# A change to a kernel

A Trainium2 kernel in raw Bass. Each change is traced through the code before it is run; then its result is given, and at the end why.

## The inputs

From the reference program:

~~~python
D_MODEL = 1024
BATCH = 1
SEQ = 512
DEPTH = 1
NSA_HEADS = 8
NSA_KV_GROUPS = 2
NSA_HPG = NSA_HEADS // NSA_KV_GROUPS
NSA_HEAD_DIM = 64
N_NSA_BRANCH = 3
CMP_LEN = 32
CMP_STRIDE = 16
CMP_HIDDEN = 128
SLC_LEN = 64
SLC_TOPK = 16
WINDOW = 512
Q_BLOCK = 128
FORCE_SCORE = 1.0e4
GLA_HEADS = 4
GLA_DK = 64
GLA_DV = 128
GLA_GATE_RANK = 16
GLA_GATE_TAU = 16.0
GLA_CHUNK = 64
ROPE_THETA = 500000.0
ROPE_DIM = NSA_HEAD_DIM // 4
D_FF = (8 * D_MODEL + 3 * 256 - 1) // (3 * 256) * 256
EPS = 1e-6
NEG_INF = -1e30
NSA_Q_COLS = NSA_HEADS * NSA_HEAD_DIM
NSA_KV_COLS = N_NSA_BRANCH * 2 * NSA_KV_GROUPS * NSA_HEAD_DIM
NSA_GATE_COLS = NSA_HEADS * N_NSA_BRANCH
GLA_QK_COLS = GLA_HEADS * GLA_DK
GLA_V_COLS = GLA_HEADS * GLA_DV
MERGE_COLS = 2 * D_MODEL
IN_COLS = NSA_Q_COLS + NSA_KV_COLS + NSA_GATE_COLS + 2 * GLA_QK_COLS + 2 * GLA_V_COLS + GLA_GATE_RANK + MERGE_COLS
DEPTH_2 = 4
N_MIXERS = 3
N_MLA_LAYERS = (DEPTH_2 + 2) // 3
N_SWA_LAYERS = (DEPTH_2 + 1) // 3
def setup_inputs(seed=0):
    out = dict(first_inputs(seed))
    for name, value in second_inputs(seed + 1).items():
        if name != "x":
            out[name + "_2"] = value
    return out
def setup_inputs(seed=0):
    import zlib
    import numpy as np
    out = dict(_drawn_inputs(seed))
    spreads = {}
    factors = {'norm_mix': 3.541,
     'cmp_pe_k': 8.0,
     'cmp_pe_v': 3.364,
     'gla_gate_b': 3.56,
     'gla_norm': 7.549,
     'norm_ffn': 4.023,
     'norm_final': 2.828,
     'mla_q_norm_2': 8.0,
     'mla_kv_norm_2': 8.0,
     'swa_sinks_2': 8.0}
    for name, (base, spread) in spreads.items():
        noise = np.random.default_rng([zlib.crc32(name.encode()), seed]).standard_normal(out[name].shape)
        drawn = base * np.exp(spread * noise) if base else spread * noise
        out[name] = jnp.asarray(drawn.astype(out[name].dtype))
    for name, factor in factors.items():
        out[name] = (out[name] * factor).astype(out[name].dtype)
    return out
~~~

## The kernel

This version passes the check below. Parts that the changes do not touch are left out, as marked.

~~~python
import numpy as np
import concourse.bass as bass
from concourse import mybir
from contextlib import ExitStack
F = mybir.dt.float32
R = mybir.dt.float32r
B16 = mybir.dt.bfloat16
I32 = mybir.dt.int32
ALU = mybir.AluOpType
ACT = mybir.ActivationFunctionType
AX = mybir.AxisListType
mult, add, sub = ALU.mult, ALU.add, ALU.subtract
T = 512
D = 1024
NT = 4
# ... lines 16 to 21 stand in the diff
C_ID, C_MASK, C_NROPE, C_MROPE, C_SEL, C_FOX, C_GLA, C_DIST, C_END = 0, 128, 256, 320, 448, 464, 468, 1492, 1748
ALL = slice(None)
LEVELS = (256, 128, 64, 32, 16, 8, 4, 2, 1)
# ... lines 25 to 30 stand in the diff
CHUNKS = ((0, 6), (6, 6), (12, 6), (18, 4))
PAIRS = 3
BANDS = [(j, i) for j in range(NT) for i in (j, j + 1) if i < NT]
def tile(i):
    return slice(128 * i, 128 * i + 128)
def half(h):
    return slice(64 * (h % 2), 64 * (h % 2) + 64)
# ... lines 38 to 47 left out
class Signal:
    def __init__(self, sem, by=1):
        self.sem, self.by, self.n, self.values, self.counted = sem, by, 0, {}, False
    def next(self, *key):
        self.n += self.by
        if key and not self.counted:
            self.values[key] = self.n
        return (self.sem, self.by)
    def now(self):
        return (self.sem, self.n)
    def at(self, *key):
        return (self.sem, self.values[key] if self.counted else self.values.get(key, 0))
class Engine:
    def __init__(self, raw):
        self.raw, self.seen = raw, {}
    def wait_ge(self, *events):
        for sem, value in events:
            if value > self.seen.get(sem.name, 0):
                self.raw.wait_ge(sem, value)
                self.seen[sem.name] = value
def paced_steps(n, jobs, slots, score, value, after=lambda p: [], gates=False):
# ... lines 69 to 72 left out
        for kind, x in these:
# ... lines 74 to 88 left out
    for p in range(n):
        steps.append(("turn", p))
        if p + 1 < n:
            steps.append(("norm", p + 1))
# ... lines 93 to 108 left out
def program(nc, A, out):
    top = ExitStack()
    with top:
        names = {}
        def signal(name, by=1):
            return Signal(top.enter_context(nc.semaphore(name)), by)
        def alloc(cm, name, shape, dt=F, side="left"):
            names[name] = names.get(name, 0) + 1
            return cm.enter_context(nc.sbuf_tensor(f"{name}_{names[name]}", shape, dt, side=side))
# ... lines 118 to 122 left out
        GB = alloc(top, "GB", [128, 2, D], side="right")
        ST = alloc(top, "ST", [128, NT, 24], side="right")
        CST = alloc(top, "CST", [128, C_GLA], side="right")
        PS = [top.enter_context(nc.psum_tensor(f"PS{i}", [128, 512], F)) for i in range(8)]
        IDN = CST[:, C_ID:C_ID + 128]
# ... lines 128 to 133 stand in the diff
            H0 = alloc(cm, "H", [128, 2, D])
            LR, GW2 = alloc(cm, "LR", [16, T]), alloc(cm, "W2", [16, 256])
            WARM, ONES, ROW = alloc(cm, "warm", [128, T], B16), alloc(cm, "ones", [128, 128]), alloc(cm, "row", [128, D])
        with ExitStack() as cm:
            OB, OA = splits(cm, "OB", [128, 4, T]), splits(cm, "OA", [128, 4, T])
            with ExitStack() as c1:
                QR, QT = alloc(c1, "QR", [128, 4, T]), alloc(c1, "QT", [128, 4, T])
                KV = alloc(c1, "KV", [128, NT, T])
                KS = [alloc(c1, "KS", [128, T]) for _ in range(2)]
# ... lines 143 to 145 left out
                with ExitStack() as c2:
# ... lines 147 to 154 left out
                    GC, S, Z, EX, T1 = (new(n, [128, T])[:, :] for n in ("C", "S", "Z", "EX", "T1"))
                    DG = new("DG", [128, 2, NT, 128])[:, :, :, :]
                    PF = [alloc(c2, "PF", [32, 128]) for _ in range(2)]
                    CW2 = [alloc(c2, "W2", [128, 64]) for _ in range(2)]
                    HR, tn = [alloc(c2, "HR", [128, 128]) for _ in range(2)], alloc(c2, "tn", [128, 2, 64])
# ... lines 160 to 163 left out
                    with ExitStack() as c3:
                        KX = [splits(c3, "KX", [128, 560]) for _ in range(2)]
                        KF = alloc(c3, "KF", [128, 560])
                        KF8 = KF.rearrange("p (r q) -> p r q", r=8)
                n_att = attention(c1)
# ... lines 169 to 186 left out
        with ExitStack() as cm:
            FS = splits(cm, "FS", [128, 7, PAIRS, 256])
            HT = [t.rearrange("p f q t -> p (f q t)")[:, 0:4 * T].rearrange("p (f t) -> p f t", t=T) for t in FS]
            SG = [alloc(cm, "sg", [128, T]) for _ in range(2)]
            HF, SF = (alloc(cm, n, [128, 4, 256]) for n in ("hf", "sf"))
            WP, W13 = alloc(cm, "WP", [128, PAIRS, 2, D]), alloc(cm, "W13", [128, PAIRS, 2, T])
            W4 = alloc(cm, "W4", [128, PAIRS, T])
            H2 = WP[:, 0, :, :]
        with ExitStack() as cm:
            CQ, CK = splits(cm, "CQ", [128, 3, T]), splits(cm, "CK", [128, 2, T])
            m_GT = alloc(cm, "GT", [128, 8, T])
            m_QT, m_KT = alloc(cm, "QT", [128, T]), alloc(cm, "KT", [128, T])
            QRT, KRT = alloc(cm, "QRT", [128, 8, T]), alloc(cm, "KRT", [128, T])
            m_V = alloc(cm, "V", [128, NT, D])
# ... lines 201 to 208 left out
            m_att = attention(cm)
        with ExitStack() as cm:
            s_QT, s_KT = alloc(cm, "QT", [128, 8, T]), alloc(cm, "KT", [128, 4, T])
            s_V, s_GT = alloc(cm, "V", [128, NT, 256]), alloc(cm, "GT", [128, 8, T])
            SB = [alloc(cm, "SB", [128, 2, T]) for _ in range(2)]
            s_P = [[alloc(cm, "P", [128, 2, T]) for _ in range(2)] for _ in range(2)]
            s_PT = [alloc(cm, "PT", [128, 7, 128]) for _ in range(2)]
            s_sm = [alloc(cm, "sm", [128, 20]) for _ in range(2)]
            SK, DIST = alloc(cm, "SK", [128, 16]), alloc(cm, "DIST", [128, 256])
        with ExitStack() as cm:
            f_QT, f_KT = alloc(cm, "QT", [128, 8, T]), alloc(cm, "KT", [128, 8, T])
            f_V, f_GT = alloc(cm, "V", [128, NT, D]), alloc(cm, "GT", [128, 8, T])
            CB, CX = alloc(cm, "CB", [96, 2, T], B16), alloc(cm, "CX", [128, 8, 2, T], B16)
# ... lines 222 to 228 stand in the diff
        gla_steps = [("scan", 0)]
        beside = {0: ["gv0", "gv1", "gv2", "gv3", "q0", "q1", "q2", "q3", "qr kv0", "kv1"],
                  1: ["kv2", "kv3", "qt ck", "kt cv", "m0", "ck0 ck8", "cv0 cv8", "ca m1", "cb m2", "m3 co"]}
        for dp in range(2):
            for li in range(10):
                gla_steps.append(("level", (dp, li)))
                gla_steps += [("job", name) for name in beside[dp][li].split()]
                if (dp, li) in ((1, 0), (1, 1)):
                    gla_steps.append(("turned" if li else "normed", 0))
# ... lines 238 to 243 left out
        mla_steps = paced_steps(
            8, ["g4", "g5", "v1", "g6", "g7"], [2, 0, 1, 0, 0, 0, 0, 1, 1],
            lambda p: [[("need", "g4")], [("prep", 1), ("norm", 0), ("need", "g5")]][p] if p < 2 else [], lambda p: [("need", f"v{p // 4}")],
# ... lines 247 to 251 left out
        for f in range(2, 8):
            fox_jobs += [f"q{f}", f"k{f}", f"g{f - 2}"] + (["v1"] if f == 5 else [])
        fox_steps = paced_steps(8, fox_jobs + ["g6", "g7"], [5, 3, 3, 4, 3, 3, 0, 1, 1], lambda p: [("need", f"q{p}"), ("need", f"k{p}")] + [("need", "q2")] * (p == 1),
                               lambda p: [("need", f"v{p // 4}")], gates=True)
        cst_in = signal("cst_in", 16)
        x_loaded, x_again = ([signal(f"{n}{i}", 16) for i in range(NT)] for n in ("x_loaded", "x_again"))
        gain_in = [signal(f"gain_in{j}", 16) for j in range(2)]
        raw_in = [signal(f"raw_in{i}", 16) for i in range(RAW_SLOTS)]
        weight_hi, weight_lo = signal("weight_hi"), signal("weight_lo")
        weight_used = signal("weight_used")
        psum_full = signal("psum_full")
        scores_full, turned_full, values_full = signal("scores_full"), signal("turned_full"), signal("values_full")
        by_act, by_dve, by_pool = signal("by_act"), signal("by_dve"), signal("by_pool")
        gla_in = [signal(f"gla_in{j}", 16) for j in range(4)]
        cmp_in = [signal(f"cmp_in{j}", 16) for j in range(2)]
        mask_in, sink_in, bias_in = signal("mask_in", 16), signal("sink_in", 16), signal("bias_in", 16)
        pair_in = [signal(f"pair_in{q}", 16) for q in range(PAIRS)]
        norm_in = [signal(f"norm_in{j}", 16) for j in range(2)]
# ... lines 270 to 280 stand in the diff
                return W13[:, q, :, :].rearrange("p a n -> p (a n)")
            if kind in ("even", "odd"):
                return WP[:, q, ("even", "odd").index(kind), :]
            if kind == "fours":
                return W4[:, 2 * q:min(2 * q + 2, PAIRS), :].rearrange("p a n -> p (a n)")
            return Wr[ring[i] % RAW_SLOTS][:, :]
        def split_ready(i):
            kind, c, q = homes[i]
            if kind == "odd":
                return pair_in[q].at(c)
            if kind == "ring":
                return raw_in[ring[i] % RAW_SLOTS].at(i)
# ... lines 293 to 295 left out
        def tensor(raw):
            e = Engine(raw)
            pe = raw
            idle, tenants = list(range(6)), {b: [] for b in range(8)}
            count = [0]
            def take(key):
                b = idle.pop(0)
                bank[key] = PS[b]
                return b
            def done(signal, *key):
                if not signal.counted:
                    due[signal, key] = min(count[0] + AHEAD + (key[:2] == ("swa", 1)) + 2 * (key == ("fu", 21)), len(used) + W_SLOTS)
                return signal.next(*key)
# ... lines 309 to 313 left out
            def weight(srcs, n, home=("ring", 0, 0)):
                i = count[0]
# ... lines 316 to 335 left out
            def proj_T(key, src, rhs, ready, *readers):
                i, n, kts = columns(src)
                b = take(key)
                e.wait_ge(weight_lo.at(i), *free(b), *ready)
                for a in range(kts):
                    ins = mm3(PS[b][0:n, :], part(i, a, n), pair(rhs, ALL, a, ALL), a == 0, a == kts - 1)
                ins.then_inc(*done(psum_full, *key))
                used[i] = psum_full.now()
                give(b, *readers)
            def first_T(s, products):
                ws = [(columns(src), take(key)) for key, src, _ in products]
                for h in range(2):
                    c = slice(256 * h, 256 * h + 256)
                    for f, (((i, n, kts), b), (key, _, _)) in enumerate(zip(ws, products)):
                        if h == 0 and f in (1, len(ws) - 1):
                            turn_tile(before[s], 2 if f == 1 else 3)
                        e.wait_ge(weight_lo.at(i), *free(b), normed(before[s], 2 * h + 1))
                        for a in range(kts):
                            ins = mm3(PS[b][0:n, c], part(i, a, n), pair(XT, ALL, a, c), a == 0, a == kts - 1)
                        if h:
                            ins.then_inc(*done(psum_full, *key))
# ... lines 357 to 359 left out
            def first_N(s, key, src, n, reader):
# ... lines 361 to 365 left out
                for h in range(2):
                    for f, (i, a1, k) in enumerate(ws):
                        if h == 0 and f in (1, len(ws) - 1):
                            turn_tile(before[s], 2 if f == 1 else 3)
                        for t in (2 * h, 2 * h + 1):
                            e.wait_ge(weight_lo.at(i), *free(bs[t]), normed(before[s], t))
                            for a in range(k):
                                ins = mm3(PS[bs[t]][:, 0:n], pair(XT, ALL, a1 + a, tile(t)), part(i, a, n), a1 + a == 0, a1 + a == a0 - 1)
                            if a1 + k == a0:
                                ins.then_inc(*done(psum_full, *key, t))
                                if t == 3:
                                    used[i] = psum_full.now()
                            elif t == 3:
                                ins.then_inc(*weight_used.next())
# ... lines 380 to 382 left out
            def rows_part(key, bs, i, a1, k, kts, n, lhs, ready):
                for t in range(NT):
                    e.wait_ge(weight_lo.at(i), *free(bs[t]), *ready(t))
                    for a in range(k):
                        ins = mm3(PS[bs[t]][:, 0:n], pair(lhs, ALL, a1 + a, tile(t)), part(i, a, n), a1 + a == 0, a1 + a == kts - 1)
                    if a1 + k == kts:
                        ins.then_inc(*done(psum_full, *key, t))
                        if t == NT - 1:
                            used[i] = psum_full.now()
                    elif t == NT - 1:
                        ins.then_inc(*weight_used.next())
# ... lines 394 to 402 left out
            def transposes(b, blocks, key, full):
# ... lines 404 to 406 left out
                ins.then_inc(*done(full, *key))
            def turn_tile(s, i):
                H = rms.get(s)
                src = X[:, i, :] if H is None else H[:, i % 2, :]
                for c in range(2):
                    b = take(("xt", s, i, c))
                    e.wait_ge(by_dve.at("normed", s, i, c), *free(b), cst_in.at("all"))
                    transposes(b, [(src[:, tile(4 * c + j)], 128 * j) for j in range(4)], ("xt", s, i, c), psum_full)
                    give(b, (by_dve, ("xt", s, i, c)))
            def outproj(s, src, lhs, ready, norm=True, turned=True):
# ... lines 417 to 419 left out
                for a in range(kts - tail):
                    w = weight([(src[:, a:a + 1, :], 0)], D)
                    for i in range(NT):
                        for c in range(2):
                            e.wait_ge(weight_lo.at(w), *free(bs[i][c]), *ready(a))
                            ins = mm3(PS[bs[i][c]][:, :], pair(lhs, ALL, a, tile(i)), part(w, 0, D, 512 * c, 512 * c + 512), a == 0, False)
                    ins.then_inc(*weight_used.next())
# ... lines 427 to 429 left out
                for i in range(NT):
                    if i == 0:
                        for c in range(2):
                            for w, a in ws[:ahead]:
                                e.wait_ge(weight_lo.at(w), *free(bs[i][c]), *ready(a))
                                mm3(PS[bs[i][c]][:, :], pair(lhs, ALL, a, tile(i)), part(w, 0, D, 512 * c, 512 * c + 512), a == 0, False)
                    for c in range(2):
                        for w, a in ws[ahead:] if i == 0 else ws:
                            e.wait_ge(weight_lo.at(w), *free(bs[i][c]), *ready(a))
                            ins = mm3(PS[bs[i][c]][:, :], pair(lhs, ALL, a, tile(i)), part(w, 0, D, 512 * c, 512 * c + 512), a == 0, a == kts - 1)
                            if i == NT - 1 and c == 1 and a < kts - 1:
                                ins.then_inc(*weight_used.next())
                                used[w] = weight_used.now()
                        ins.then_inc(*done(psum_full, "y", s, i, c))
                        give(bs[i][c], (by_dve, ("y" if s in ("ffn0", "ffn1", *rms) else "normed", s, i, c)))
                    if norm and turned and i in (1, 2):
                        turn_tile(s, i - 1)
                used[ws[-1][0]] = psum_full.at("y", s, NT - 1, 1)
            def scores(s, p, products, ready):
                bs = {(u, i): take(("score", s, p, u, i)) for i in (1, 2, 3) for u in range(2)}
                places = {(u, i): (bs[u, HOST[i]], c0) for u, i, c0 in SCORES}
                for n, (operands, order) in enumerate(products):
                    last = {(u, HOST[i]): (u, i) for u, i in order} if n == len(products) - 1 else {}
                    for u, i in order:
                        b, c0 = places[u, i]
                        cols = 128 * (i + 1)
                        ends = last.get((u, HOST[i])) == (u, i)
                        e.wait_ge(*free(b), *ready)
                        ins = pe.matmul(PS[b][:, c0:c0 + cols], *operands(u, i, cols), start=n == 0 and i != 0, stop=ends)
                        if ends:
                            ins.then_inc(*done(scores_full, s, p, u, HOST[i]))
# ... lines 461 to 463 left out
            def turn(s, p, Ps):
                P = Ps[p % len(Ps)]
                for g, group in enumerate(TURNS):
                    b = take(("turn", s, p, g))
                    e.wait_ge((by_act if group[0][0] and s != "nsa" else by_dve).at("probs", s, p), *free(b))
                    cols = [(u, i, j) for u, j in group for i in range(j, NT)]
                    transposes(b, [(P[:, u, OFF[i] + 128 * j:OFF[i] + 128 * j + 128], 128 * c) for c, (u, i, j) in enumerate(cols)],
                               (s, p, g), turned_full)
                    give(b, (by_act if g in BY_ACT else by_dve, ("turned", s, p, g)))
            def values(s, p, PT, v, o, start=True, last=None):
                for j, groups in ((0, (0, 1)), (1, (2, 3)), (3, ()), (2, (4,))):
                    e.wait_ge(*[(by_act if g in BY_ACT else by_dve).at("turned", s, p, g) for g in groups])
                    for u in range(2):
                        ins = pe.matmul(o[half(u), 128 * j:512], v(u, j), PT[:, u, PLACE[j]:PLACE[j] + 512 - 128 * j],
# ... lines 478 to 483 stand in the diff
            def busy(n):
                for _ in range(n):
                    pe.matmul(PS[5][:, :], WARM[:, 0:128], WARM[:, :], start=True, stop=True)
            e.wait_ge(by_dve.at("warm"))
            busy(8)
            e.wait_ge(by_dve.at("ones"), row_in.at("all"))
            for c in range(2):
                ins = pe.matmul(PS[6 + c][:, :], ONES[:, :], ROW[:, HALVES[c]], start=True, stop=True)
            ins.then_inc(*done(psum_full, "gain"))
# ... lines 493 to 497 left out
            ws = [weight([(x, 0)], 512) for x, _ in cut(w[:, :, 2344:2856], 512)]
            for f, t in ((0, 0), (ALL, 1), (1, 0), (0, 1), (1, 1), (2, 0), (2, 1), (ALL, 2), (3, 0), (3, 1),
# ... lines 500 to 504 left out
                e.wait_ge(weight_lo.at(i), *free(bs[t]), normed("n0", t))
                for a in range(2):
                    ins = mm3(PS[bs[t]][:, :], pair(XT, ALL, 2 * f + a, tile(t)), part(i, a, 512), f == a == 0, f == 3 and a == 1)
                if f == 3:
                    ins.then_inc(*done(psum_full, "gr", t))
                    if t == 3:
                        used[i] = psum_full.now()
                elif t == 3:
                    ins.then_inc(*weight_used.next())
                    used[i] = weight_used.now()
# ... lines 515 to 521 left out
            for nm, c in (("gq", 0), ("ga", 0), ("ga", 1), ("gk", 0), ("gq", 1), ("gk", 1)):
                if nm == "ga":
                    b = take(("ga", c))
                    e.wait_ge(*free(b), gla_in[0].at("all"), by_act.at("lr"))
                    pe.matmul(PS[b][:, :], GW2[:, tile(c)], LR[:, :], start=True, stop=True).then_inc(*done(psum_full, "ga", c))
# ... lines 527 to 536 left out
            def nsa_job(name):
# ... lines 538 to 567 left out
                elif name in ("ck0", "ck8", "cv0", "cv8"):
# ... lines 569 to 572 left out
                    e.wait_ge(weight_lo.at(i), *free(b), by_dve.at("kx", j))
# ... lines 574 to 576 left out
                    if l0 == 8:
                        ins.then_inc(*done(psum_full, "ch", j))
                        used[i] = psum_full.now()
                        give(b, (by_act, ("ch", j)))
                    else:
                        ins.then_inc(*weight_used.next())
# ... lines 583 to 593 left out
                elif name == "co":
                    for j in range(2):
                        for g in range(2):
# ... lines 597 to 602 left out
                            ins.then_inc(*done(psum_full, "co", j, g))
# ... lines 604 to 616 left out
            for kind, x in gla_steps:
                if kind == "job":
                    nsa_job(x)
                elif kind == "level":
# ... lines 621 to 635 left out
                    for n, (o, l, r) in enumerate(ps):
                        for hh, b in enumerate(bs):
# ... lines 638 to 640 left out
                            if n == len(ps) - 1:
                                ins.then_inc(*done(psum_full, "gl", dp, li, hh))
# ... lines 643 to 645 left out
                elif kind == "sum":
# ... lines 647 to 650 left out
                    for i in range(NT):
# ... lines 652 to 664 left out
                        if i % 2:
                            ins.then_inc(*done(psum_full, "gs", dp, i // 2))
# ... lines 667 to 674 left out
            P, PT, _ = n_att
# ... lines 676 to 682 left out
            for kind, x in nsa_steps:
# ... lines 684 to 689 left out
                elif kind == "score":
                    if c == 0:
# ... lines 692 to 698 left out
                        ins.then_inc(*done(psum_full, "cmp", a))
# ... lines 700 to 724 left out
            def seven(c, f0):
                whole = [(wd[:, f0:f0 + 1, :], 0)]
                A, B, C, E = ([take(("dn", c, x, v)) for v in range(2)] for x in "ABCE")
                def product(bs, v, w, h, j, q, start, stop, again=False):
                    e.wait_ge(weight_lo.at(w), *free(bs[v]), by_dve.at("fs", c, q))
                    f = [t[:, j, q, tile(v)] for t in FS]
                    return mm3(PS[bs[v]][:, :], f, part(w, 0, D, 512 * h, 512 * h + 512), start, stop, again)
                for q in range(PAIRS):
                    w2, w13 = weight(whole, D, ("even", c, q)), weight(whole, D, ("sums", c, q))
                    for bs, w, h, j, x in ((A, w2, 0, 0, "A"), (B, w2, 1, 5, "B"), (C, w13, 0, 4, "C"), (E, w13, 1, 3, "E")):
                        for v in range(2):
                            ins = product(bs, v, w, h, j, q, q == 0, q == PAIRS - 1)
                            if q == PAIRS - 1:
                                ins.then_inc(*done(psum_full, "dn", c, x, v))
                        if h:
                            if q < PAIRS - 1:
                                ins.then_inc(*weight_used.next())
# ... lines 742 to 744 left out
                for q in range(PAIRS):
# ... lines 746 to 748 left out
                    for bs, w, h, j, x, read in ((A, wo, 0, 1, "A2", by_dve.at("dn", c, "A", 1)), (C, wo, 1, 6, "C2", by_dve.at("dn", c, "C", 1)),
                                                 (E, w4, q % 2, 2, "E2", by_dve.at("dn", c, "E", 1))):
                        e.wait_ge(read)
                        for v in range(2):
                            ins = product(bs, v, w, h, j, q, False, q == PAIRS - 1, again=True)
                            if q == PAIRS - 1:
                                ins.then_inc(*done(psum_full, "dn", c, x, v))
                        if h or (x == "E2" and q == PAIRS - 1):
                            if q < PAIRS - 1:
                                ins.then_inc(*weight_used.next())
# ... lines 759 to 777 left out
            def mla(li):
# ... lines 779 to 781 left out
                P, PT, _ = m_att
# ... lines 783 to 845 left out
            for kind, x in swa_steps:
# ... lines 847 to 855 left out
                elif kind == "score":
                    for t in range(2):
                        bs = [take(("score", s, x, u, t)) for u in range(2)]
                        for i in (2 * t, 2 * t + 1):
                            lo = max(0, i - 1)
                            c0 = 256 * (i % 2)
                            for u, b in enumerate(bs):
                                e.wait_ge(*free(b), by_dve.at(s, f"k{x // 4}"), by_act.at(s, f"q{x}"))
                                ins = pe.matmul(PS[b][:, c0 + (128 if i == 0 else 0):c0 + 256], s_QT[half(u), x, tile(i)],
                                                s_KT[half(u), x // 2, 128 * lo:128 * i + 128], start=True, stop=True)
                                if i % 2:
                                    ins.then_inc(*done(scores_full, s, x, u, t))
                        for u, b in enumerate(bs):
                            give(b, (by_dve, ("biased", s, x, u, t)))
                elif kind == "turn":
                    for u in range(2):
                        for g, part_ in enumerate((BANDS[0:4], BANDS[4:7])):
                            b = take(("turn", s, x, u, g))
                            e.wait_ge(by_dve.at("probs", s, x), *free(b))
                            transposes(b, [(s_P[x % 2][u][:, i // 2, 256 * (i % 2) + (128 if i == j else 0):256 * (i % 2) + (256 if i == j else 128)],
                                            128 * n) for n, (j, i) in enumerate(part_)], (s, x, u, g), turned_full)
                            give(b, (by_dve if g else by_act, ("turned", s, x, u, g)))
                elif kind == "value":
                    b = take((s, "o", x))
                    e.wait_ge(by_act.at("turned", s, x, 1, 0), by_dve.at("turned", s, x, 1, 1), *free(b), by_dve.at(s, "v", 3))
                    for i in range(NT):
                        js = [j for j in (i - 1, i) if j >= 0]
                        for j in js:
                            for u in range(2):
                                ins = pe.matmul(PS[b][half(u), tile(i)], s_V[:, j, 64 * (x // 2):64 * (x // 2) + 64],
                                                s_PT[u][:, BANDS.index((j, i)), :], start=j == js[0], stop=j == i)
                    ins.then_inc(*done(values_full, s, x))
                    give(b, (by_dve, (s, "o", x)))
# ... lines 889 to 895 stand in the diff
                f = int(x[1])
                if x == "k1" or x[0] == "q":
                    decay_loads[count[0]] = f - (x == "q1")
                if x[0] == "g":
                    gate(s, f, w[:, :, 3088:4112])
# ... lines 901 to 911 left out
            fox_job("v0")
            for kind, x in fox_steps:
                if kind == "job":
                    fox_job(x)
                elif kind == "score":
# ... lines 917 to 928 stand in the diff
        def scalar(raw):
            e = Engine(raw)
            act = raw
            parts = [0]
            def weights(signal, *key):
                rounded(due[signal, key])
            def rounded(n):
                while parts[0] < min(len(pieces), n):
# ... lines 937 to 941 left out
                    act.copy(Wh[i % W_SLOTS][:, 0:m], raw_of(i)[:, 0:m]).then_inc(*weight_hi.next(i))
                    parts[0] += 1
            def after(signal, *key):
                weights(signal, *key)
                e.wait_ge(signal.at(*key))
            def logs():
                act.preload_act_table_set("natural_log_exp_and_others")
            def gains(s, *rows):
                for j, r in enumerate(rows):
                    act.dma_start(GB[:, j, :], r.rearrange("(o n) -> o n", o=1).broadcast_to([128, D])).then_inc(*gain_in[j].next(s))
# ... lines 952 to 991 left out
                    if turns and i == 3:
                        turned_tile(s, i - 1)
            def high(dst, src, *key):
                act.copy(dst, src).then_inc(*by_act.next(*key))
            def exps(s, p, Ps, sm):
# ... lines 997 to 1005 stand in the diff
                        *by_act.next("exp", s, p, u, i))
            def normalise(s, p, Ps, sm):
                P = Ps[p % len(Ps)]
                e.wait_ge(by_dve.at("sums", s, p))
                for i in range(NT):
                    q = P[:, 1, OFF[i]:OFF[i] + 128 * (i + 1)]
                    act.activation(q, q, ACT.Copy, scale=sm[:, 20 + i:21 + i]).then_inc(*by_act.next("probs", s, p))
            def turned(s, p, PT):
                for g in BY_ACT:
                    u = TURNS[g][0][0]
                    base, n = PLACE[TURNS[g][0][1]], 512
                    after(turned_full, s, p, g)
                    if p:
                        after(values_full, s, p - 1)
                    act.copy(PT[:, u, base:base + n], bank["turn", s, p, g][:, 0:n]).then_inc(*by_act.next("turned", s, p, g))
# ... lines 1021 to 1023 left out
            def gated(s, f):
                after(psum_full, "g", s, 7)
                weights(values_full, s, f)
# ... lines 1027 to 1035 left out
            act.dma_start(X[:, 0, HALVES[0]], x_in[:, 0, HALVES[0]]).then_inc(*x_loaded[0].next("first"))
            e.wait_ge(row_zero.at("all"), by_dve.at("row"))
            act.dma_start(ROW[0:1, :], A["norm_mix"]).then_inc(*row_in.next("all"))
            logs()
            def turned_first(i):
                turned_tile("n0", i, lambda signal, *key: e.wait_ge(signal.at(*key)))
# ... lines 1042 to 1148 left out
            P, PT, sm = n_att
# ... lines 1150 to 1185 left out
            for f in range(8):
# ... lines 1187 to 1191 left out
                if f >= 4:
                    act.dma_start(X[:, f - 4, :], x_in[:, f - 4, :]).then_inc(*x_again[f - 4].next("all"))
# ... lines 1194 to 1217 left out
            def mla(li):
                s = f"mla{li}"
                P, PT, sm = m_att
# ... lines 1221 to 1298 left out
            for kind, x in swa_steps:
                if second is not None and kind in ("turn", "norm", "score"):
# ... lines 1301 to 1315 left out
                elif kind == "turn":
                    for u in range(2):
                        after(turned_full, s, x, u, 0)
                        if x:
                            after(values_full, s, x - 1)
                        act.copy(s_PT[u][:, 0:4, :].rearrange("p a b -> p (a b)"), bank["turn", s, x, u, 0][:, 0:512]).then_inc(
                            *by_act.next("turned", s, x, u, 0))
                elif kind == "out":
                    gated(s, x)
# ... lines 1325 to 1331 stand in the diff
            for j in range(2):
                act.dma_start(FB[16 * j:16 * j + 16, :], A["fox_b_f_2"].rearrange("o h -> h o")).then_inc(*bias_in.next("all"))
            abs_log((s, "f"), FZ[:, :], FT[:, :])
            queries(s, "q0", 0)
            for kind, x in fox_steps:
                if kind == "job":
                    if x[0] == "g":
                        gate(s, int(x[1]))
# ... lines 1340 to 1350 stand in the diff
            norm_tail(s)
            mla(1)
        def vector(raw):
            e = Engine(raw)
            ve = raw
# ... lines 1356 to 1373 left out
            def rms_tile(s, i):
# ... lines 1375 to 1385 left out
                e.wait_ge(psum_full.at("gain") if s == "n0" else gain_in[0].at(s))
# ... lines 1387 to 1393 left out
            def layer_tile(s, i):
# ... lines 1395 to 1400 left out
                e.wait_ge(by_dve.at("mean", s, i), gain_in[0].at(s), gain_in[1].at(s))
# ... lines 1402 to 1449 left out
            def maxima(s, p, sm):
                for n, (u, i, c0) in enumerate(SCORES):
                    h = HOST[i]
                    if n == 0 or h != HOST[SCORES[n - 1][1]]:
                        for v in range(2):
                            e.wait_ge(scores_full.at(s, p, v, h))
# ... lines 1456 to 1460 left out
                    ve.reduce_max(sm[:, 4 * u + i:4 * u + i + 1], bank["score", s, p, u, h][:, c0:c0 + 128 * (i + 1)], AX.X,
                                  negate=True).then_inc(*by_dve.next("max", s, p, u, i))
            def normalise(s, p, Ps, sm, gate=None, between=lambda: None):
                P = Ps[p % len(Ps)]
                e.wait_ge(by_act.at("exp", s, p, 1, 3))
                ve.reciprocal(sm[:, 16:24], sm[:, 8:16]).then_inc(*by_dve.next("sums", s, p))
                e.wait_ge(by_dve.now())
                if gate is not None:
                    r = sm[:, 16:24].rearrange("p (u i) -> p u i", u=2)
                    ve.tensor_tensor(r, r, gate, mult).then_inc(*by_dve.next("sums", s, p))
                    e.wait_ge(by_dve.now())
                between()
                for u in range(2 if s == "nsa" else 1):
# ... lines 1474 to 1479 stand in the diff
                        e.wait_ge(turned_full.at(s, p, g))
                        if p:
                            e.wait_ge(values_full.at(s, p - 1))
                        b = bank["turn", s, p, g]
                        if len(group) == 2 and group[0][0] != group[1][0]:
                            copy(PT[:, :, 1024:1280], b[:, :].rearrange("p (u t) -> p u t", u=2), "turned", s, p, g)
                        else:
                            base = PLACE[group[0][1]]
                            copy(PT[:, group[0][0], base:base + 512], b[:, :], "turned", s, p, g)
# ... lines 1489 to 1492 left out
            def gate_values(s, f):
                G = GT[s][:, f, :]
                e.wait_ge(values_full.at(s, f), by_dve.at("g", s, f))
# ... lines 1496 to 1507 left out
            e.wait_ge(cst_in.at("all"))
# ... lines 1509 to 1522 left out
            for dp in range(2):
                e.wait_ge(psum_full.at("ga", dp), by_dve.now())
                ve.tensor_scalar(Z, bank["ga", dp][:, :], BC[:, dp:dp + 1], None, add).then_inc(*by_dve.next("ga", dp))
# ... lines 1526 to 1660 left out
            P, PT, sm = n_att
# ... lines 1662 to 1766 left out
            def mla(li):
                s = f"mla{li}"
                P, PT, sm = m_att
# ... lines 1770 to 1811 left out
                def prep(x):
                    e.wait_ge(psum_full.at(s, "pk", x))
                    if x:
                        e.wait_ge(scores_full.at(s, x - 1, 1, 3))
# ... lines 1816 to 1852 left out
            def biased(x, u):
                B, m = SB[u], s_sm[u]
                slope = 2.0 ** (-0.5 * (2 * x + u + 1))
                for t in range(2):
                    b = bank["score", s, x, u, t]
                    e.wait_ge(scores_full.at(s, x, u, t), sink_in.at("all"))
# ... lines 1859 to 1874 left out
            for kind, x in swa_steps:
# ... lines 1876 to 1888 left out
                elif kind == "norm":
                    for u in range(2):
# ... lines 1891 to 1896 left out
                        for i in range(NT):
                            q = p[:, i // 2, 256 * (i % 2):256 * (i % 2) + 256]
                            ve.tensor_scalar(q, q, m[:, 12 + i:13 + i], None, mult).then_inc(*by_dve.next("probs", s, x))
                elif kind == "turn":
                    for u in range(2):
                        e.wait_ge(turned_full.at(s, x, u, 1))
                        if x:
                            e.wait_ge(values_full.at(s, x - 1))
                        copy(s_PT[u][:, 4:7, :].rearrange("p a b -> p (a b)"), bank["turn", s, x, u, 1][:, 0:384], "turned", s, x, u, 1)
                elif kind == "gate":
                    gate_values(s, x)
                elif kind == "out":
# ... lines 1909 to 1915 stand in the diff
            log_sigmoid((s, "f"), FC[:, :], FZ[:, :], FT[:, :], 1.0)
            e.wait_ge(by_dve.now())
            ve.memset(FT[:, :], 1.0).then_inc(*by_dve.next())
            e.wait_ge(by_dve.now())
            ve.tensor_tensor_scan(FZ[:, :], FT[:, :], FC[:, :], 0.0, mult, add).then_inc(*by_dve.next())
# ... lines 1921 to 1932 left out
            def fox_job(x):
# ... lines 1934 to 1938 left out
                elif x[0] == "v":
                    rows(s, (s, "v", f), lambda i: f_V[:, i, 512 * f:512 * f + 512], 512)
            fox_job("v0")
            for kind, x in fox_steps:
                if kind == "job":
                    fox_job(x)
# ... lines 1945 to 1953 stand in the diff
                    gated(s, x)
            norm_tail(s)
            mla(1)
        def gpsimd(raw):
            e = Engine(raw)
            def sums(c, q):
                w, t = WP[:, q, :, :], W13[:, q, :, :]
                e.wait_ge(pair_in[q].at(c))
                if c:
                    e.wait_ge(weight_lo.at(at_home["fours", c - 1, q // 2]))
                raw.tensor_tensor(t[:, 0, :], w[:, 0, HALVES[0]], w[:, 0, HALVES[1]], add).then_inc(*by_pool.next())
                raw.tensor_tensor(t[:, 1, :], w[:, 0, HALVES[1]], w[:, 1, HALVES[1]], add).then_inc(*by_pool.next("sums", c, q))
                e.wait_ge(by_pool.now())
                raw.tensor_tensor(w[:, 0, HALVES[1]], t[:, 0, :], w[:, 1, HALVES[1]], add).then_inc(*by_pool.next("even", c, q))
                e.wait_ge(by_pool.now())
                raw.tensor_tensor(W4[:, q, :], w[:, 0, HALVES[1]], w[:, 1, HALVES[0]], add).then_inc(*by_pool.next("fours", c, q))
            raw.memset(ROW[:, HALVES[0]], 0.0).then_inc(*row_zero.next("all"))
            for i, (srcs, n) in enumerate(pieces):
                if i in pair_sums:
                    sums(*pair_sums[i])
                m = srcs[0][0].shape[1] * n
                r, h, l = raw_of(i), Wh[i % W_SLOTS], Wl[i % W_SLOTS]
                e.wait_ge(weight_hi.at(i))
                parts = 4 if i < beside_scans[0] else 1
                for q in range(parts):
                    cs = slice(m * q // parts, m * (q + 1) // parts)
                    ins = raw.tensor_tensor(l[:, cs], r[:, cs], h[:, cs].bitcast(F), sub)
                ins.then_inc(*weight_lo.next(i))
        def sync(raw):
            e = Engine(raw)
            raw.dma_start(X[:, 0, HALVES[1]], x_in[:, 0, HALVES[1]]).then_inc(*x_loaded[0].next("first"))
            raw.dma_start(CST[:, :], A["cst"][:, 0:C_GLA]).then_inc(*cst_in.next("all"))
            for i, (srcs, n) in enumerate(pieces):
                if 1 <= i < NT:
                    raw.dma_start(X[:, i, :], x_in[:, i, :]).then_inc(*x_loaded[i].next("first"))
                if i in decay_loads:
                    p = decay_loads[i]
# ... lines 1991 to 1996 stand in the diff
                        e.wait_ge(weight_lo.at(at_home["fours", c - 1, q // 2]), weight_lo.at(at_home["odd", c - 1, q]))
                    else:
                        e.wait_ge(normed("mix", 3))
                    raw.dma_start(WP[:, q, :, :], src).then_inc(*pair_in[q].next(c))
                if i not in ring:
                    continue
                slot = ring[i] % RAW_SLOTS
                if ring[i] >= RAW_SLOTS:
                    e.wait_ge(weight_lo.at(ringed[ring[i] - RAW_SLOTS]))
                for src, c, *p0 in srcs:
# ... lines 2007 to 2009 left out
                    raw.dma_start(dst, src).then_inc(*raw_in[slot].next(i))
            o_v = out.rearrange("o (i p) d -> p (o i) d", p=128)
            for i in range(NT):
                for c in range(2):
                    e.wait_ge(by_dve.at("normed", "mla1", i, c))
                    raw.dma_start(o_v[:, i, HALVES[c]], X[:, i, HALVES[c]]).then_inc(*stored[i].next("all"))
# ... lines 2016 to 2020 left out
        for s in signals:
# ... lines 2022 to 2075 left out
~~~

## The check

Each version is built for the chip and then run in the instruction-level simulator with its race detector on. The run must end, and the outputs must be finite and agree with the reference within bounds. A version can fail by a data race, a semaphore race, a deadlock, NaN or inf, wrong values, a read of memory that it has not written, or a refusal by the build. The simulator fills memory that was never written with NaN and refuses most reads of bytes that still belong to an earlier tile.

## Change 1, to the kernel above

~~~diff
--- before.py
+++ after.py
@@ -16,6 +16,7 @@
 RAW_SLOTS = 3
 W_SLOTS = 5
 AHEAD = 3
+MOVE_AHEAD = 6
 PIECE = 1024
 OFF = (0, 128, 384, 768)
 ALPHA = 8.0 ** 0.25
@@ -25,6 +26,7 @@
 HALVES = (slice(0, 512), slice(512, D))
 TURNS = (((0, 0),), ((1, 0),), ((0, 1), (0, 3)), ((1, 1), (1, 3)), ((0, 2), (1, 2)))
 PLACE = (0, 512, 1024, 896)
+FIRST = (0, 4, 7, 9)
 BY_ACT = (1, 3)
 SCORES = ((0, 1, 0), (1, 1, 0), (0, 2, 0), (0, 0, 384), (1, 2, 0), (1, 0, 384), (0, 3, 0), (1, 3, 0))
 HOST, LAST = (2, 1, 2, 3), (0, 1, 0, 3)
@@ -128,6 +130,8 @@
         x_in = A["x"].rearrange("o (i p) d -> p (o i) d", p=128)
         def attention(cm, depth=2):
             return [alloc(cm, "P", [128, 2, 1280]) for _ in range(depth)], alloc(cm, "PT", [128, 2, 1280]), alloc(cm, "sm", [128, 24])
+        def blocks(cm):
+            return alloc(cm, "P", [128, 2, 1280]), alloc(cm, "Z", [128, 4, 640]), alloc(cm, "PT", [128, 4, 640]), alloc(cm, "sm", [128, 24])
         def splits(cm, name, shape, **k):
             return [alloc(cm, name + "hl"[i], shape, R, **k) for i in range(2)]
         with ExitStack() as cm:
@@ -222,7 +226,7 @@
             with ExitStack() as c1:
                 FZ, FT, FC = (alloc(c1, n, [32, T]) for n in ("FZ", "FT", "FC"))
                 FB, FP = alloc(c1, "FB", [32, 1]), alloc(c1, "FP", [32, T], B16)
-            f_att = attention(cm)
+            f_att = blocks(cm)
         GT = {"mla0": m_GT, "swa": s_GT, "fox": f_GT, "mla1": m_GT}
         before = {"mix": "n0", "ffn": "mix", "mla0": "ffn", "swa": "mla0", "fox": "swa", "mla1": "fox"}
         rms = {"n0": H0, "mix": H1, "ffn": None}
@@ -270,11 +274,12 @@
         decay_in = [signal(f"decay_in{p}", 16) for p in range(8)]
         row_zero, row_in = signal("row_zero"), signal("row_in", 16)
         stored = [signal(f"stored{i}", 16) for i in range(NT)]
-        signals = [*decay_in, row_zero, row_in, cst_in, *x_loaded, *x_again, *gain_in, *raw_in, *pair_in, weight_hi, weight_lo, weight_used, psum_full, scores_full,
+        moved = signal("moved", 16)
+        signals = [moved, *decay_in, row_zero, row_in, cst_in, *x_loaded, *x_again, *gain_in, *raw_in, *pair_in, weight_hi, weight_lo, weight_used, psum_full, scores_full,
                    turned_full, values_full, by_act, by_dve, by_pool, *gla_in, *cmp_in, mask_in, sink_in, bias_in, *norm_in, *stored]
         pieces, used, bank, due = [], {}, {}, {}
         beside_scans = [0]
-        homes, ring, ringed, at_home, pair_loads, pair_sums, decay_loads = [], {}, [], {}, {}, {}, {}
+        homes, ring, ringed, at_home, pair_loads, pair_sums, decay_loads, block_moves = [], {}, [], {}, {}, {}, {}, {}
         def raw_of(i):
             kind, c, q = homes[i]
             if kind == "sums":
@@ -478,6 +483,13 @@
                                         start=start and j == 0, stop=last is not None and last == [] and j == 2)
                 for l, r, u in last or []:
                     ins = pe.matmul(o[half(u), :], l, r, start=False, stop=True)
+                ins.then_inc(*done(values_full, s, p))
+            def values_blocks(s, p, PT, v, o):
+                q_rows = PT[:, :, :].rearrange("p a (u t q) -> p u t a q", u=2, q=32)
+                e.wait_ge(moved.at(s, p))
+                for j in range(NT):
+                    for u in range(2):
+                        ins = pe.matmul(o[half(u), 128 * j:512], v(u, j), q_rows[:, u, FIRST[j]:FIRST[j] + NT - j, :, :], start=j == 0, stop=j == NT - 1)
                 ins.then_inc(*done(values_full, s, p))
             def gate(s, f, src):
                 proj_T(("g", s, f), src[:, :, tile(f)], XT, [normed(before[s], 3)], (by_dve, ("g", s, f)))
@@ -889,7 +901,7 @@
             outproj(s, by_rows(A["swa_w_out_2"][0]), XT, lambda a: [by_dve.at("swa", "out", a)])
             s, x_ready = "fox", [normed("swa", 3)]
             w = by_rows(A["fox_w_in_2"][0])
-            P, PT, _ = f_att
+            _, _, PT, _ = f_att
             first_T("fox", [((s, "f"), [(w[:, :, 3072:3088], 0), (w[:, :, 3072:3184], 16)], [(by_dve, (s, "f"))]),
                             ((s, "q0"), w[:, :, 0:128], [(by_act, (s, "q0"))]), ((s, "k0"), w[:, :, 1024:1152], [(by_dve, (s, "k0"))])])
             def fox_job(x):
@@ -917,12 +929,13 @@
                     scores(s, x, [(lambda u, i, n: (f_QT[half(u), x, tile(i)], f_KT[half(u), x, 0:n]), paired),
                                   (decay_part(x), paired)],
                            [by_act.at(s, f"q{x}"), by_dve.at(s, f"k{x}"), decay_in[x].at("all")])
-                elif kind == "turn":
-                    turn(s, x, P)
+                elif kind == "norm":
+                    n = count[0] + MOVE_AHEAD + (x == 7)
+                    block_moves[n] = x
                 elif kind == "value":
                     b = take((s, "o", x))
                     e.wait_ge(by_dve.at(s, "v", x // 4, 3), *free(b))
-                    values(s, x, PT, lambda u, j: f_V[:, j, 128 * x + 64 * u:128 * x + 64 * u + 64], PS[b], last=[])
+                    values_blocks(s, x, PT, lambda u, j: f_V[:, j, 128 * x + 64 * u:128 * x + 64 * u + 64], PS[b])
                     give(b, (by_dve, (s, "o", x)))
             outproj(s, by_rows(A["fox_w_out_2"][0]), XT, lambda a: [by_dve.at("fox", "out", a)])
             mla(1)
@@ -997,9 +1010,11 @@
                 P = Ps[p % len(Ps)]
                 for u, i, c0 in SCORES:
                     n = 128 * (i + 1)
-                    if p >= len(Ps):
+                    if s != "fox" and p >= len(Ps):
                         after(turned_full, s, p - len(Ps), 4)
                     weights(scores_full, s, p, u, HOST[i])
+                    if s == "fox" and p:
+                        e.wait_ge(by_dve.at("blocks", s, p - 1))
                     e.wait_ge(by_dve.at("max", s, p, u, LAST[i]))
                     act.activation(P[:, u, OFF[i]:OFF[i] + n], bank["score", s, p, u, HOST[i]][:, c0:c0 + n], ACT.Exp,
                                    bias=sm[:, 4 * u + i:4 * u + i + 1], accum_out=sm[:, 8 + 4 * u + i:9 + 4 * u + i]).then_inc(
@@ -1325,7 +1340,7 @@
             logs()
             norm_tail(s)
             s = "fox"
-            P, PT, sm = f_att
+            P, _, _, sm = f_att
             e.wait_ge(by_dve.at("normed", before[s], 3, 1))
             gains(s, A["ln_g_2"][2], A["ln_b_2"][2])
             new_stage(s)
@@ -1340,11 +1355,9 @@
                     elif x[0] == "q":
                         queries(s, x, int(x[1]))
                 elif kind == "score":
-                    exps(s, x, P, sm)
+                    exps(s, x, [P], sm)
                 elif kind == "norm":
-                    normalise(s, x, P, sm)
-                elif kind == "turn":
-                    turned(s, x, PT)
+                    normalise(s, x, [P], sm)
                 elif kind == "out":
                     gated(s, x)
             logs()
@@ -1474,6 +1487,13 @@
                     for i in range(NT):
                         q = P[:, u, OFF[i]:OFF[i] + 128 * (i + 1)]
                         ve.tensor_scalar(q, q, sm[:, 16 + 4 * u + i:17 + 4 * u + i], None, mult).then_inc(*by_dve.next("probs", s, p))
+            def blocks_turned(s, p, P, PB):
+                e.wait_ge(by_dve.at("probs", s, p), by_act.at("probs", s, p), *([moved.at(s, p - 1)] if p else []))
+                z = PB[:, :, :].rearrange("p b (u t q) -> p u t b q", u=2, q=32)
+                for j in range(NT):
+                    for i in range(j, NT):
+                        ve.transpose(z[:, :, FIRST[j] + i - j, :, :], P[:, :, OFF[i] + 128 * j:OFF[i] + 128 * j + 128].rearrange("p u (b k) -> p u b k", k=32)).then_inc(
+                            *by_dve.next("blocks", s, p))
             def turned(s, p, PT):
                 for g, group in enumerate(TURNS):
                     if g not in BY_ACT:
@@ -1909,7 +1929,7 @@
                     gated(s, x)
             norm_tail(s)
             s = "fox"
-            P, PT, sm = f_att
+            P, PB, _, sm = f_att
             turned_tile(before[s], 3)
             e.wait_ge(psum_full.at(s, "f"), bias_in.at("all"))
             ve.tensor_scalar(FZ[:, :], bank[s, "f"][0:32, :], FB[:, 0:1], None, add).then_inc(*by_dve.next(s, "f"))
@@ -1945,9 +1965,8 @@
                 elif kind == "score":
                     maxima(s, x, sm)
                 elif kind == "norm":
-                    normalise(s, x, P, sm)
-                elif kind == "turn":
-                    turned(s, x, PT)
+                    normalise(s, x, [P], sm)
+                    blocks_turned(s, x, P, PB)
                 elif kind == "gate":
                     gate_values(s, x)
                 elif kind == "out":
@@ -1991,6 +2010,13 @@
                     e.wait_ge(by_dve.at("fox", "cb"))
                     for g in range(4):
                         raw.dma_start(CX[32 * g:32 * g + 6, p, :, :], CB[2 * p + g % 2:96:16, :, :]).then_inc(*decay_in[p].next("all"))
+                if i in block_moves:
+                    p = block_moves[i]
+                    _, Z, PT, _ = f_att
+                    e.wait_ge(by_dve.at("blocks", "fox", p), *([values_full.at("fox", p - 1)] if p else []))
+                    for a in range(4):
+                        for b in range(4):
+                            raw.dma_start(PT[32 * b:32 * b + 32, a, :], Z[32 * a:32 * a + 32, b, :]).then_inc(*moved.next("fox", p))
                 if i in pair_loads:
                     c, q, src = pair_loads[i]
                     if c:
~~~

### Trace

1. Hunks, in order.
 - `MOVE_AHEAD = 6` and `FIRST = (0, 4, 7, 9)`: constants.
 - `blocks(cm)`: one P [128,2,1280], Z [128,4,640], PT [128,4,640], sm; `f_att = blocks(cm)`.
 - Semaphore `moved` (by 16) and dict `block_moves`.
 - PE: `values_blocks`; the fox "turn" goes, and "norm" fills `block_moves`.
 - ACT: `exps` waits on `by_dve.at("blocks", s, p - 1)` for fox; the fox "turn" goes.
 - DVE: `blocks_turned`, called after `normalise`; the fox "turn" goes.
 - SP: 16 DMAs Z to PT per head pair, issued before the load of piece n.

2. Space. Before, per partition: two P at 10,240 B, PT 10,240 B, sm 96 B. After: P, Z and PT at 10,240 B each (4·640·4 = 10,240), sm 96 B. Both are 30,816 B, so no growth.

3. Layout. `z` views Z as u, t, b, q with 2·10·32 = 640. For j=0 the slots t are 0..3; for j=1, 4..6; for j=2, 7..8; for j=3, 9. Ten calls fill all ten slots for both u and all four b. The input is [128,2,4,32] and so is the output. Is a 32×32 transpose enough? The Trainium skill's VectorE page says this path transposes 32×32 blocks independently, so Z[32a+k, b, (u,t,q)] = P[32a+q, u, key 32b+k]. The DMA then sets PT[32b+k, a, :] = Z[32a+k, b, :], which puts key 32b+k on the partition and query 32a+q in (a,q). `q_rows[:, u, FIRST[j]:FIRST[j]+NT-j]` runs over t, a, q: columns 128(i-j)+32a+q, which is `o[half(u), 128*j:512]`. For j=0 that is 16·32 = 512 columns, for j=3 it is 128. The product is the right one. The operands are float32 in SBUF, with three free dims for the `q_rows` slice.

4. Accumulation. `start=j == 0` covers all 512 columns of the half; u=0 and u=1 occupy different quadrants, so the second start does not clear the first's bits. j=1..3 add. j=3 for u=1 is last and carries `done(values_full, s, p)`. This closes.

5. Unwritten bytes? Z is full after ten calls. The 16 DMAs cover every a,b pair, 32 partitions by 640 floats, so PT is full before `moved` reaches its total.

6. Semaphore `moved`: 16 DMAs × 16 = 256 per p. `next("fox", p)` keeps the last value: 256 for p=0, 1024 for p=3, 2048 for p=7. The skill's DMA page warns that DMAs sharing a semaphore can satisfy an intermediate wait early. Here a wait asks for the whole sum, and batch p+1 is issued only after `values_full.at("fox", p)`, which follows `moved.at(s, p)`. So no other increment can stand in.

7. Hazards on the three buffers.
 - P: blocks p read after `by_dve.at("probs", s, p)` (u=0) and `by_act.at("probs", s, p)` (u=1). Exps p overwrites after "blocks" p-1, whose stored value is its tenth increment.
 - Z: blocks p wait for `moved.at(s, p - 1)`; the DMA waits for "blocks" p.
 - PT: the DMA waits for values p-1; PE reads after `moved`.
 The first DMA write to PT follows blocks 0, which follows probabilities computed from the previous stage's output, so older readers of those bytes lie behind it. Mla1's writers come after out projections that depend on values 7. No open pair shows.

8. Does one P cause a cycle? Exps p on ACT needs blocks p-1, which needs ACT's normalise p-1. Were score p before norm p-1 in the steps, ACT would block itself. The lines building that order are partly left out. The old kernel has one `sm`: exps p writes accumulators in columns 8..15, which the reciprocal of norm p-1 reads. A correct parent therefore needs norm p-1 before score p, and the visible mla list puts `("norm", 0)` in the entry for p=1. So DVE and ACT have done norm p-1 before exps p.

9. Dictionary keys. `block_moves[n] = x` would lose an entry if two norms had equal n. The slot list is [5,3,3,4,3,3,0,1,1]; the zero is where counts for 6 and 7 could agree, and `(x == 7)` separates them: c+6 and c+7. Others have at least two jobs between. The pieces of the out projection and mla1 follow, so n stays inside `pieces`.

10. Can the in-order SP queue stop? Let c be PE's count at norm p. The move stands before piece c+6, so piece c+5 is loaded first, which needs `weight_lo` of c+2 (three raw slots). ACT rounds by `due` = count + 3: a signal at count c lets it round through c+2. The scores of p+1 are emitted at count ≥ c, and `weights(scores_full, ...)` comes before the new wait in `exps`. The Wh slot of c+2 frees with piece c-3, already consumed. So 6 = AHEAD + RAW_SLOTS agrees, and no wait on blocks p is needed to get there.
 For p=7, n = c+7 needs `weight_lo` of c+3, thus a signal at count c+1. The slots 7 and 8 give g6 and g7, and a gate projection before value 7 supplies it; their exact place is left out.

11. The opposite direction: PE might need piece c+6 before value p-1, which the move waits for. The jobs of 4 in slot 3 are q5, k5, g3 and v1, about seven pieces if v1 takes four. If value 2 came after all of these following norm 3, PE would wait on a load behind the move. Placing that value lies in omitted lines 74 to 108; the printed lines do not establish such a position, so this remains a possibility only.

12. Removed blocks. `turn`, both `turned` calls, and `after(turned_full, ...)` go together for fox; `exps` skips `turned_full` by `s != "fox"`. The banks taken by "turn" simply stay idle. Rounding due at those signals is picked up by later `weights` calls with larger counts.

13. Weighing: arithmetic, coverage, counts and reuse all close. The riskiest new access is the DMA into PT while PE may still read it, closed by `values_full.at("fox", p - 1)`. The remaining doubt is a hang through SP's ordered queue around slot 3 or the last move, whose step positions are left out. The forecast is a pass.

Verdict before the run: it passes the check (chance of passing: 75 in 100).

### Result

The version deadlocked.

~~~text
DeadlockException: Deadlock detected!
simulate(): machine quiescent with 67 timeline(s) still parked — deadlock:
  core 0 I-11758: parked on SemWait { wait: SyncWait { sync_type: semaphore, id: 122, ant_name: Some("by_dve"), wait_mode: sem_ge_imm, wait_value: Some(1593), wait_reg: None }, receive_overhead_ns: 8 }
  core 0 I-15297: parked on SemWait { wait: SyncWait { sync_type: semaphore, id: 117, ant_name: Some("psum_full"), wait_mode: sem_ge_imm, wait_value: Some(395), wait_reg: None }, receive_overhead_ns: 7 }
[cut]
~~~

## Trying a fix

Step 11 names it: in slot 3, value 2 likely follows all seven pieces, while move 3 precedes piece c+6 and waits for values 2. The `psum_full` 395 wait likely sits behind that piece, `by_dve` 1593 behind it in turn; the message is cut. Norm 3 needs one more piece.

~~~diff
--- before.py
+++ after.py
@@ -931,5 +931,5 @@
                            [by_act.at(s, f"q{x}"), by_dve.at(s, f"k{x}"), decay_in[x].at("all")])
                 elif kind == "norm":
-                    n = count[0] + MOVE_AHEAD + (x == 7)
+                    n = count[0] + MOVE_AHEAD + (x in (3, 7))
                     block_moves[n] = x
                 elif kind == "value":
~~~

Move 3 then stands before piece c+7, so all seven pieces of slot 3 can load before it waits for values 2. Loading c+6 needs `weight_lo` of c+3, which a signal at count c+1, likely that of q5, lets ACT round. The keys stay distinct, as norm 4 comes seven pieces later. The remaining risk is a left-out step order, or a second stop near norm 7. No buffer or semaphore total changes. Chance of passing: 77 in 100.

The patched version deadlocked.

~~~text
DeadlockException: Deadlock detected!
simulate(): machine quiescent with 67 timeline(s) still parked — deadlock:
  core 0 I-11758: parked on SemWait { wait: SyncWait { sync_type: semaphore, id: 122, ant_name: Some("by_dve"), wait_mode: sem_ge_imm, wait_value: Some(1593), wait_reg: None }, receive_overhead_ns: 8 }
  core 0 I-11759: parked on DeviceAcquire { device: Engine { engine: Activation, component: WAIT_STAGE }, role: OTHER, parts: DeviceParts { mask: 65535, mode: 0 } }
  core 0 I-11760: parked on DeviceAcquire { device: Engine { engine: Activation, component: WAIT_STAGE }, role: OTHER, parts: DeviceParts { mask: 65535, mode: 0 } }
  core 0 I-11761: parked on DeviceAcquire { device: Engine { engine: Activation, component: WAIT_STAGE }, role: OTHER, parts: DeviceParts { mask: 65535, mode: 0 } }
[cut]
~~~

### A second try, on top of the first

The stop is unchanged, with ACT at `by_dve` 1593, so the first cause was wrong or only a second stop behind this one. The message is cut. `rounded` runs only on ACT. Slot 3 takes pieces c to c+6. The last signal there that ACT handles is g3, at count c+3, whose due of c+6 rounds through c+5. Piece c+6 ends v1, which only DVE reads. If score 4 precedes the jobs, as is likely, ACT next waits in `normalise` for the sums of norm 4. DVE stands before them at v1 (the earlier `psum_full` 395), and PE waits for `weight_lo` of c+6. Removing ACT's fox "turn" set this off: its `after(turned_full, ...)` rounded first. The norm step must supply that rounding, with a due taken at PE's norm.

~~~diff
--- before.py
+++ after.py
@@ -933,4 +933,5 @@
                     n = count[0] + MOVE_AHEAD + (x in (3, 7))
                     block_moves[n] = x
+                    due["norm", (x,)] = min(count[0] + AHEAD, len(used) + W_SLOTS)
                 elif kind == "value":
                     b = take((s, "o", x))
@@ -1358,4 +1359,5 @@
                     exps(s, x, [P], sm)
                 elif kind == "norm":
+                    weights("norm", x)
                     normalise(s, x, [P], sm)
                 elif kind == "out":
~~~

At norm 4 the due is c+10, so ACT rounds piece c+6 first; v1 ends and DVE moves on. The pieces after it load behind move 3, which waits only for blocks 3 and values 2, both free by then. The earlier patch stays, since it keeps c+6 in front of that move. The risk is the left-out step order, or a data race that the deadlock has hidden. Chance of passing: 77 in 100.

The patched version passed the check.

The run confirms that the second patch, with the first still in place, ends the deadlock; the patched version was not run on a chip. It cures the fault and keeps every part of the change. The extra call can hold `normalise` until a piece is loaded and its `Wh` slot is free. The piece numbers and the place of score 4 rest on left-out lines, and the cut messages do not name the signals behind the two counts. The first hunk alone left the printed stop unchanged, and no run shows that it is needed.

## Why change 1 failed

The deciding rule comes from the code: a weight piece reaches PE only after ACT writes `Wh` and Pool writes `Wl`, and in fox ACT rounds only up to `due`, when it calls `weights` or `after`. Within `v1`, `rows_part` signals `psum_full` only with the last piece, so a shortfall in any of its pieces leaves DVE waiting. Before the change, ACT's "turn" protected these lines, because `after` rounds before it waits. A chip would hang too, since these are real semaphore waits.

The trace in hindsight. Step 12 went wrong: "Rounding due at those signals is picked up by later `weights` calls with larger counts." It assumed that ACT reaches such a call, without looking for a blocking wait before it. The printed ACT code shows one: `normalise` waits first for DVE, with no rounding before it.

Step 11 had the needed count, four pieces for `v1`, though only as an "if", and step 10 had the limit c+2, but neither set four against `AHEAD = 3`. Step 11 asked only about SP's move standing before a load, and step 13 carried that hang as its doubt. Moving move 3 alone left the stop unchanged, so that suspicion did not explain it. Step 12 was also wrong that the banks taken by "turn" "simply stay idle": `take` pops from one shared list, so other products take those banks in a changed order. Nothing shown ties the deadlock to that.

Step 13's forecast of a pass rested on step 12's claim. The layout and buffer steps, 3 to 7, are consistent with the patched version's pass.

To carry over. When a change deletes a step that also advanced a paced producer, find that engine's next pacing call and check which blocking waits now come before it. Count the pieces that PE must take after the last signal at which that engine paces, up to the signal on which the blocking wait depends (here four, the last of which carries it), and compare them with the look-ahead (three).
